# A change to a kernel

A Trainium2 kernel in raw Bass. Each change is traced through the code before it is run; then its result is given, and at the end why.

## The inputs

From the reference program:

~~~python
D_MODEL = 2048
BATCH = 1
SEQ = 256
DEPTH = 1
CHUNK = 64
N_MIXERS = 4
CONV_KERNEL = 31
LN_EPS = 1e-5
RWKV_HEAD_DIM = 64
RWKV_HEADS = D_MODEL // RWKV_HEAD_DIM
DECAY_LORA = 96
AAA_LORA = 96
GATE_LORA = 256
GN_EPS = 64e-5
SHORT_KERNEL = 3
FOX_HEAD_DIM = 128
FOX_HEADS = D_MODEL // FOX_HEAD_DIM
Q_BLOCK = 128
D_FF = 4 * D_MODEL
RMS_EPS = 1e-6
D_MIX = D_MODEL
D_POOL = D_MIX // 2
POOL_WINDOWS = (2, 4, 8, 16)
N_POOL_GROUPS = len(POOL_WINDOWS)
POOL_GROUP = D_POOL // N_POOL_GROUPS
D_ATTN = D_MIX - D_POOL
N_HEADS = 8
HEAD_DIM = D_ATTN // N_HEADS
IDX_HEADS = 16
IDX_DIM = 64
INDEXER_SCALE = (IDX_HEADS * IDX_DIM) ** -0.5
MAX_TOPK = 256
N_BUCKETS = 32
MAX_DISTANCE = 128
PEER_HEADS = 8
PEER_KEYS = 128
N_EXPERTS = PEER_KEYS * PEER_KEYS
PEER_QDIM = 256
PEER_HALF = PEER_QDIM // 2
PEER_TOPK = 16
PEER_CHUNK = 128
ALPHA = (2 * DEPTH) ** 0.25
BETA = (8 * DEPTH) ** -0.25
NEG_INF = -1e30
D_IN = sum(SPLIT_SIZES)
_drawn_inputs = setup_inputs
def setup_inputs(seed=0):
    out = dict(first_inputs(seed))
    for name, value in second_inputs(seed + 1).items():
        if name != "x":
            out[name + "_2"] = value
    return out
def setup_inputs(seed=0):
    import zlib
    import numpy as np
    out = dict(_drawn_inputs(seed))
    spreads = {}
    factors = {'norm1_g': 3.041,
     'cc_b_in': 3.117,
     'cc_ln_g': 2.944,
     'cc_ln_b': 3.298,
     'ln2_b_2': 2.79,
     'norm2_g': 3.358,
     'cc_dw_b': 3.354,
     'cc_b_out': 3.996}
    for name, (base, spread) in spreads.items():
        noise = np.random.default_rng([zlib.crc32(name.encode()), seed]).standard_normal(out[name].shape)
        drawn = base * np.exp(spread * noise) if base else spread * noise
        out[name] = __import__('jax').numpy.asarray(drawn.astype(out[name].dtype))
    for name, factor in factors.items():
        out[name] = (out[name] * factor).astype(out[name].dtype)
    return out
~~~

## The kernel

This version passes the check below. Parts that the changes do not touch are left out, as marked.

~~~python
from contextlib import ExitStack
import concourse.bass as bass
from concourse import mybir
F32 = mybir.dt.float32
F32R = mybir.dt.float32r
U32 = mybir.dt.uint32
ACT = mybir.ActivationFunctionType
ALU = mybir.AluOpType
AX = mybir.AxisListType.X
P = 128
TOK = 256
NT = TOK // P
D = 2048
KT = D // P
D_FF = 4 * D
TAPS = 31
PAD = TAPS - 1
PE_TAPS, LAST_TAPS = 2, 11
CONV_STEPS = 2 * (TAPS - PE_TAPS + 2)
LAST_STEPS = 2 * (TAPS - LAST_TAPS + 1)
LN_EPS, RMS_EPS = 1e-5, 1e-6
ALPHA = 2 ** 0.25
HEADS = 8
IDX_HEADS = 16
IDX_DIM = 64
IDX_SCALE = (IDX_HEADS * IDX_DIM) ** -0.5
TOPK = 64
NEG = -1e30
TAKEN = -3e38
WINDOWS = (2, 4, 8, 16)
BUCKETS = 32
PEER_HEADS = 8
PEER_TOPK = 16
KEYS = 128
SLOTS = PEER_HEADS * PEER_TOPK
RING = 8
DENSE = 1344
CUTS = (0, 512, 1024, DENSE)
PIECES = len(CUTS) - 1
EARLY = CUTS[2]
REST = D - DENSE
V_SLOTS = 5
V_ROWS = 6
G_IN, G_OUT, G_MLP, G_PROJ, G_MIX, G_QRY, G_END = 0, 8, 12, 44, 54, 58, 62
SUBS = 8
PARTS = 4
PART = TOK // 2 // PARTS
HALF = SLOTS // 2
SHARE = HALF // PARTS
PART_ROWS = ("s0 s1 s2 s3 r0 r1 r2 r3 " * 2
             + "s0 s1 s2 s3 x1 x2 r2 r3 " * 2
             + "s0 s1 s2 s3 x1 x2 x3 s0 s1 s2 s3 x1 x2 x3 x4 s0 "
# ... lines 53 to 59 stand in the diff
C_ID, C_ONE, C_IOTA, C_CAUSAL, C_CNT, C_HOT, C_ALPHA, C_END = 0, 128, 256, 384, 896, 1920, 2304, 2432
V_N1, V_N2, V_FIN, V_BV, V_BG, V_DWB, V_LNG, V_LNB, V_BOUT, V_L1G, V_L1B, V_PSC, V_END = (
    0, 16, 32, 48, 64, 80, 96, 112, 128, 144, 160, 176, 184)
PROJ_ORDER = (8, 9, 0, 1, 4, 5, 2, 3, 6, 7)
CHOSEN = ((0, 0, 0), (0, 0, 1), (0, 1), (0, 2), (1, 0, 0), (1, 0, 1), (0, 3), (1, 1), (1, 2), (1, 3))
SCORED = ((0, 0, 0), (1, 0, 0), (0, 0, 1), (1, 0, 1), (0, 1), (1, 1), (0, 2), (1, 2), (0, 3), (1, 3))
def build(nc, a, out):
    with ExitStack() as ctx:
        def sem(name):
            return ctx.enter_context(nc.semaphore(name))
        def at(name, offset, shape, dtype=F32):
            return nc.alloc_sbuf_tensor_at(name, [shape[0], *shape[1:]], dtype, offset=offset)
        KB = 1024
        base = (nc.sbuf_base + 63) // 64 * 64
        o_x, o_t, o_ah, o_al = base, base + 16 * KB, base + 32 * KB, base + 48 * KB
        o_raw, o_hi, o_lo = base + 64 * KB, base + 96 * KB, base + 112 * KB
        o_z = base + 128 * KB
        o_c = o_z + 64 * KB
        X = at("X", o_x, [P, KT, TOK])
        T = at("T", o_t, [P, KT, TOK])
        fold = T[:, KT - 4:KT]
        A = at("A", o_ah, [P, 2, KT, TOK], F32R)
        assert o_al == o_ah + KT * TOK * 4
        A_hi, A_lo = A[:, 0], A[:, 1]
        raw = at("raw", o_raw, [P, 4, 4, 512])
        w_hi = at("w_hi", o_hi, [P, 4, 2, 512], F32R)
        w_lo = at("w_lo", o_lo, [P, 4, 2, 512], F32R)
        cst = at("cst", o_c, [P, C_END])
        o = o_c + C_END * 4
        VT = at("VT", o, [P, V_END]); o += V_END * 4
        dwT = at("dwT", o, [P, KT, 32]); o += KT * 32 * 4
        mean_sb = at("mean_sb", o, [P, TOK]); o += TOK * 4
        root = at("root", o, [P, TOK]); o += TOK * 4
        rstd = at("rstd", o, [P, TOK]); o += TOK * 4
        rb = at("rb", o, [BUCKETS, HEADS]); o += 64
        warm = at("warm", o, [P, 8]); o += 64
        assert o <= nc.sbuf_usable_end, (o, nc.sbuf_usable_end)
        ident = cst[:, C_ID:C_ID + P]
        ones = cst[:, C_ONE:C_ONE + P]
        alpha_id = cst[:, C_ALPHA:C_ALPHA + P]
        xnat = at("xnat", o_z + 16 * KB, [P, NT, D])
        xsc = at("xsc", o_z + 32 * KB, [P, NT, D])
        dwn = at("dwn", o_z + 56 * KB, [P, D // 4])
        vecs = at("vecs", o_al + 8 * KB, [P, 2, P])
        rbB = at("rbB", o_z + 44 * KB, [BUCKETS, HEADS, P])
        xstat = at("xstat", o_al + 13 * KB, [P, NT, 8])
        brow = at("brow", o_z + 32 * KB, [P, HEADS, 384])
        Z = at("Z", o_z, [P, KT, TOK])
        B = at("B", o_z + 16 * KB, [P, 2, KT, TOK], F32R)
        B_hi, B_lo = B[:, 0], B[:, 1]
        upad = at("upad", o_z + 48 * KB, [P, 2, PAD + TOK])
        sig = at("sig", o_z + 51 * KB, [P, 2, TOK])
        diag = at("diag", o_z + 53 * KB, [P, 2, LAST_TAPS, P])
        relu = at("relu", o_z + 48 * KB, [P, 4, TOK])
        sq = at("sq", o_z + 52 * KB, [P, 4, TOK])
        tile_sum = at("tile_sum", o_z + 56 * KB, [P, TOK])
        rstd2 = at("rstd2", o_z + 57 * KB, [P, TOK])
        xsq = at("xsq", o_z + 58 * KB, [P, 4, TOK])
        proj = at("proj", o_z, [P, 40, TOK])
        wt = at("wt", o_z + 48 * KB, [P, KT, IDX_DIM + IDX_HEADS])
        twice = at("twice", o_z + 54 * KB, [IDX_DIM, 2, IDX_DIM])
        kw = at("kw", o_z + 55 * KB, [IDX_DIM + IDX_HEADS, TOK])
        BT = at("BT", o_z + 40 * KB, [P, HEADS, TOK])
        kidx = at("kidx", o_z + 58 * KB, [P, TOK])
        widx = at("widx", o_z + 59 * KB, [P, NT, IDX_HEADS])
        score = at("score", o_z + 59 * KB + 256, [P, TOK])
        work = at("work", o_z + 60 * KB + 256, [P, TOK])
        keep = at("keep", o_z + 61 * KB + 256, [P, NT, TOK])
        top8 = at("top8", o_z + 63 * KB + 256, [P, 8])
        stat = at("stat", o_z + 63 * KB + 512, [P, 2, HEADS])
        shift = at("shift", o_z + 62 * KB, [P, 2, TOK])
        mix_sum = at("mix_sum", o_z + 56 * KB, [P, TOK])
        L = (at("L0", o_z + 32 * KB, [P, HEADS, P]), at("L1", o_z + 48 * KB, [P, HEADS, TOK]))
        pT = (at("pT0", o_z + 36 * KB, [P, HEADS, P]), at("pT1", o_t, [P, 2 * HEADS, P]))
        poolw = at("poolw", o_t, [P, 4, 2, 256])
        pbuf = at("pbuf", o_t + 8 * KB, [P, 2, 2, 16 + TOK])
        vnat = at("vnat", o_t + 8 * KB, [P, NT, HEADS * P])
        qh = at("qh", o_z, [P, KT // 2, TOK])
        wq_spare = (at("wq_t", o_t, [P, 8, 512]), at("wq_z1", o_z + 8 * KB, [P, 4, 512]), at("wq_z2", o_z + 24 * KB, [P, 4, 512]))
        def query_weight(g, k):
# ... lines 140 to 160 left out
        eid = at("eid", o, [P, NT, SLOTS], U32); o += KB
        o_gate = o
        gate = at("gate", o, [P, NT, SLOTS]); o += KB
        dots = at("dots", o, [P, NT, SLOTS]); o += KB
        gelu = at("gelu", o, [P, NT, SLOTS]); o += KB
        coef = at("coef", o, [P, NT, SLOTS]); o += KB
        eijs = at("eijs", o, [P, NT, 2, SLOTS]); o += 2 * KB
# ... lines 168 to 184 left out
        part_coef = at("part_coef", o_z + 16 * KB - 512, [P, SLOTS])
# ... lines 186 to 219 left out
        bank = [psum(f"bank{m}") for m in range(4)]
# ... lines 221 to 231 left out
        consts_in, cst2_in, rows_in = sems("consts_in", "cst2_in", "rows_in")
# ... lines 233 to 252 left out
        subk_in, subT_ps, subT_ok, hn_ps, hn_ok = sems("subk_in", "subT_ps", "subT_ok", "hn_ps", "hn_ok")
# ... lines 254 to 270 left out
        turned_ps, turned_ok, pe_dot_ps, pe_dot_ok = cst2_in, brow_out, rows_in, consts_in
        TURNED_PS, TURNED_OK, PE_DOT_PS, PE_DOT_OK = 16, 16, 32, 16 * 11
        rowT = at("rowT", o_t, [P, 2, D])
        turn_banks = (bank[0], bank[1], bank[3], misc[0])
        def pe_dot(n):
            return (bank[2], misc[1], misc[2], misc[3])[(n - len(PE_ROWS)) % 4][:, 0:P]
# ... lines 277 to 298 left out
        def _(sp):
# ... lines 300 to 360 left out
            sp.wait_ge(row_used, RING + NT * SLOTS)
# ... lines 362 to 375 left out
        def _(pool):
# ... lines 377 to 398 left out
            def gather(table, t, first, n):
                with pool.Fori(0, n // (2 * RING)) as r:
                    for half in range(2):
                        nc.gpsimd.tensor_copy(ering[:, half, :],
                                              eid[:, t, bass.ds((2 * r + half) * RING + first % SLOTS, RING)]
# ... lines 404 to 411 left out
            def shared_rounds(first, n):
                for N in range(first, first + n):
                    nc.gpsimd.tensor_copy(ering[:, N % 2, :], eid[:, 0, N * RING:N * RING + RING]).then_inc(ering_ok, 1)
                    pool.wait_ge(ering_ok, N + 1)
                    for j in range(RING):
                        pool.wait_ge(row_used, N * RING + j + 1)
                        if (N - 1, j) in PE_ROWS:
                            pool.wait_ge(turned_ps, TURNED_PS + 4 * (PE_ROWS.index((N - 1, j)) + 1))
# ... lines 420 to 422 left out
            for t in range(NT):
                pool.wait_ge(bank_done[3], G_END if t else G_QRY)
                for h in range(2):
                    pool.wait_ge(eid_ok, CHOSEN.index((t, 0, h)) + 1)
                    gather(a["peer_u"][0], t, t * SLOTS + h * SLOTS // 8, SLOTS // 8)
                for g in range(1, 2 if t else 4):
# ... lines 429 to 431 left out
                    else:
                        gather(a["peer_u"][0], t, t * SLOTS + g * SLOTS // 4, SLOTS // 4)
            pool.wait_ge(eid_ok, len(CHOSEN) + 1)
            for n, name in enumerate(PART_ROWS):
                N = SLOTS + HALF + n
# ... lines 437 to 446 left out
                pool.wait_ge(row_used, RING + max([N - RING] + [SLOTS + HALF + m for m in before]) + 1)
# ... lines 448 to 458 left out
            def value_experts(Q, half, t):
                nc.gpsimd.tensor_copy(ering[:, half, :], eid[:, t, bass.ds((Q - t * (SLOTS // RING)) * RING, RING)]
                                      ).then_inc(vring_ok, 1)
                pool.wait_ge(vring_ok, Q + 1)
            V_FIRST = NT * SLOTS // RING
            pool.wait_ge(row_used, RING + NT * SLOTS)
            value_experts(0, 0, 0)
            value_rows(V_FIRST, 0, 0, V_ROWS)
            pool.wait_ge(mat_ok, 2 + 2 * SLOTS // 4)
# ... lines 468 to 470 left out
            pairs = SLOTS // RING // 2
# ... lines 472 to 477 left out
        def _(pe):
# ... lines 479 to 761 left out
                    pe.wait_ge(bank_free[3], G_QRY + 2)
                score(misc[t], t, 0, 2)
            def second_head():
                pe.wait_ge(bank_free[0], G_QRY + 2)
                pe.wait_ge(bank_free[1], G_QRY + 2)
                pe.wait_ge(hn_ok, 4)
                for t in range(NT):
                    score(misc[2 + t], t, 2, 2)
            def key_scores(g):
                def work():
                    pe.wait_ge(bank_free[3], G_QRY + g + 2)
                    pe.wait_ge(hn_ok, 4)
                    if g != 2:
                        pe.wait_ge(key_ok, SCORED.index((1, g - 2) if g == 3 else (1, 0, 1)) + 1)
                    for t in range(NT):
                        score(misc[2 * (g % 2) + t], t, 4 * g, 4)
                return work
            def head_0_queries(t):
                banks = (bank[0], bank[1]) if t == 0 else (bank[2], bank[3])
                for m in range(2):
                    pe.wait_ge(bank_free[2 * t + m], G_QRY + 1)
                for k in range(KT):
                    if t and k == 4:
                        first_head(0)
                    pe.wait_ge(n_out["ln1"], k + 1)
                    pe.wait_ge(raw_in[k // 4], (G_QRY + 9) * 16)
                    for m in range(2):
                        last = nc.tensor.matmul(banks[m][:, 0:P], raw[:, k // 4, k % 4, m * P:(m + 1) * P],
                                                X[:, k, t * P:(t + 1) * P], start=(k == 0), stop=(k == KT - 1))
                        if k == KT - 1:
                            last.then_inc(bank_done[2 + m] if t else fq_ps, 1)
            def head_1_queries(m):
                pe.wait_ge(fq_ok, FQ_OK + m + 1)
                for k in range(KT):
                    last = nc.tensor.matmul(bank[m][:, 0:TOK], raw[:, k // 4, k % 4, (2 + m) * P:(3 + m) * P], X[:, k, :],
                                            start=(k == 0), stop=(k == KT - 1))
                    if m == 1 and k % 2 and k < KT - 1:
                        last.then_inc(sub_used, 1)
                last.then_inc(bank_done[m], 1)
            def queries(g, hooks):
                for s in range(SUBS):
                    if s in hooks:
                        hooks[s]()
                    if g % 2 == 0:
                        pe.wait_ge(raw_in[s // 2], (G_QRY + 10) * 16)
                    elif s == 0:
                        pe.wait_ge(wq_t_in, 16 + 16 * (g // 2 + 1))
                    elif s == 4:
                        pe.wait_ge(wq_z_in, 64 + 32 * (g // 2 + 1))
                    for m in range(4):
                        if s == 0:
                            pe.wait_ge(bank_free[m], G_QRY + g + 1)
                        for k in range(2):
                            kt = 2 * s + k
                            last = nc.tensor.matmul(bank[m][:, 0:TOK],
                                                    query_weight(g, kt)[:, m * P:(m + 1) * P],
                                                    X[:, kt, :], start=(kt == 0), stop=(kt == KT - 1))
                        if s == SUBS - 1:
                            last.then_inc(bank_done[m], 1)
            subkeys_turned()
            head_0_queries(0)
            head_0_queries(1)
            first_head(1)
            head_1_queries(0)
            pe.wait_ge(key_ok, SCORED.index((1, 0, 0)) + 1)
            tokens_turned(0)
            head_1_queries(1)
            second_head()
            queries(1, {})
            for g in range(2, 4):
                queries(g, {2: key_scores(g - 1)})
            key_scores(3)()
            tokens_turned(4)
            pe.sem_inc(quad_ps, 2)
            pe.sem_inc(piece_used, 2 * PIECES)
            def turn_keys(t):
                pe.wait_ge(eid_ok, CHOSEN.index((t, 3)) + 1)
                for k in range(2):
                    last = nc.tensor.transpose(misc[t][:, k * P:(k + 1) * P], eijs[:, t, k, :], ident)
                last.then_inc(keyT_ps, 1)
            acc = ((bank[0], bank[1], misc[0]), (bank[2], bank[3], misc[1]))
            def turn_weights():
                pe.wait_ge(coef_ok, 1)
                pe.wait_ge(pe_dot_ok, PE_DOT_OK + 2)
                nc.tensor.transpose(misc[2][:, 0:P], coef[:, 0, :], ident).then_inc(coefT_ps, 1)
            def alpha_tokens(t):
                for c in range(PIECES):
                    last = nc.tensor.matmul(acc[t][c][:, 0:CUTS[c + 1] - CUTS[c]], alpha_id,
                                            hnat[:, t, CUTS[c]:CUTS[c + 1]], start=True, stop=False)
                last.then_inc(alpha_ps, 1)
            def part_tokens(q):
                for c in range(4):
                    pe.wait_ge(hn_ok, 9 + max(4 * q + c - 1, 0))
                    nc.tensor.matmul((bank[2], misc[1])[c % 2][:], pick[:, q, :], hnat[:, 1, 512 * c:512 * c + 512],
                                     start=True, stop=True).then_inc(hn_ps, 1)
            def to_parts(src, at_col, n):
                pe.wait_ge(half_ok, n)
                for q in range(PARTS):
                    last = nc.tensor.matmul(bank[3][:, at_col + q * HALF:at_col + (q + 1) * HALF], pick[:, q, :], src,
                                            start=True, stop=True)
                last.then_inc(half_ps, 1)
            def part_weights(q):
                pe.wait_ge(coef_ok, 3 + q)
                pe.wait_ge(mat_ok, 2 + min(TOK // 2 // 4 + q * PART // 4, EARLY_STEPS + 1))
                nc.tensor.matmul(misc[2][:, 0:PART], coef[:, 1, :], ident[:, q * PART:(q + 1) * PART], start=True, stop=False)
                nc.tensor.matmul(misc[2][:, 0:PART], part_coef[:], stack[:], start=False, stop=True).then_inc(coefT_ps, 1)
            def quads(first, rounds):
                with pe.Fori(first, first + rounds) as r:
                    for h in range(2):
                        q = 2 * r + h
                        if 2 * first < EARLY_STEPS:
                            pe.wait_ge(oh_ok, 13 * q + 13)
                        else:
                            pe.wait_ge(oh_ok, 5 * q + (8 * EARLY_STEPS + 5))
                        pe.wait_ge(mat_ok, q + 1)
                        for i in range(4):
                            last = nc.tensor.matmul(misc[2 + h][:, i * P:(i + 1) * P], hot[:, h, 1, i, :],
                                                    hot[:, h, 0, i, :], start=True, stop=True)
                        last.then_inc(quad_ps, 1)
            def row_turned(n):
                r, j = PE_ROWS[n]
                pe.wait_ge(row_in[j], 16 * r + 16)
                for c in range(4):
                    if n:
                        pe.wait_ge(turned_ok, TURNED_OK + 4 * (n - 1) + c + 1)
                    for i in range(4):
                        d = slice((4 * c + i) * P, (4 * c + i + 1) * P)
                        last = nc.tensor.transpose(turn_banks[c][:, i * P:(i + 1) * P], row(0, j)[:, d], ident)
                    last.then_inc(turned_ps, 1)
            def row_dots(n):
                if n >= 4:
                    r, j = PE_ROWS[n - 4]
                    pe.wait_ge(row_used, RING + (r + 1) * RING + j + 1)
                for k in range(KT):
                    if k % 4 == 0:
                        pe.wait_ge(turned_ok, TURNED_OK + 4 * n + k // 4 + 1)
                    last = nc.tensor.matmul(pe_dot(n), rowT[:, n % 2, k * P:(k + 1) * P], X[:, k, 0:P],
                                            start=(k == 0), stop=(k == KT - 1))
                last.then_inc(pe_dot_ps, 1)
            for m in range(4):
                pe.wait_ge(bank_free[m], G_END + 1)
            pe.wait_ge(hn_ok, 8)
            for n, (r, j) in enumerate(PE_ROWS):
                row_turned(n)
                row_dots(n)
            pe.wait_ge(turned_ok, TURNED_OK + 4 * len(PE_ROWS))
            turn_keys(0)
            pe.wait_ge(row_used, RING + (SLOTS // RING - 1) * RING)
            part_tokens(0)
            pe.wait_ge(key_neg_ok, 1)
            alpha_tokens(0)
            turn_weights()
            quads(0, 8)
            to_parts(eid_half[:], 0, 1)
            quads(8, 8)
            to_parts(gate[:, 1, HALF:SLOTS], 256, 2)
            pe.wait_ge(hn_ok, 13)
            turn_keys(1)
            pe.wait_ge(keyT_ok, 1)
            part_tokens(1)
            for q in range(2):
                part_weights(q)
                part_tokens(2 + q)
                if q:
                    pe.wait_ge(half_ok, 3)
                    pe.wait_ge(hn_ok, 9 + 4 * PARTS)
                    alpha_tokens(1)
# ... lines 929 to 935 left out
            pe.wait_ge(mat_ok, 2 + 2 * SLOTS // 4)
# ... lines 937 to 958 left out
        def _(act):
# ... lines 960 to 1277 left out
            for g in range(1, 4):
                if g > 1:
                    group_scores(g - 1)
                for m in range(4):
                    query_out(g, m)
            group_scores(3)
            tokens_out(4)
            def hot_quad(t, r, h):
                q, first = 2 * r + (h + 32 * t), 8 * r + 4 * h
                act.wait_ge(quad_ps, q + 1)
                act.sem_inc(passed, 1)
                for k in range(2):
                    for i in range(4):
                        nc.scalar.activation(hot[:, h, k, i, :], cst[:, C_IOTA:C_IOTA + KEYS], ACT.Abs,
                                             bias=neg_key[:, k, bass.ds(first + i, 1)]).then_inc(oh_ok, 1)
                act.wait_ge(oh_ok, 13 * q + 8)
                act.sem_inc(passed, 1)
                nc.scalar.activation(hot[:, h], hot[:, h], ACT.Relu, bias=cst[:, C_IOTA + 1:C_IOTA + 2], scale=-2.0
                                     ).then_inc(oh_ok, 1)
                act.wait_ge(oh_ok, 13 * q + 9)
                act.sem_inc(passed, 1)
                for i in range(4):
                    nc.scalar.activation(hot[:, h, 0, i, :], hot[:, h, 0, i, :], ACT.Copy,
                                         scale=coefT[:, t, bass.ds(first + i, 1)]).then_inc(oh_ok, 1)
            def weights_out(t, q, r, h):
                act.wait_ge(quad_ps, 2 * r + (h + 8 * q + 32 * t + 3))
                act.sem_inc(passed, 1)
                nc.scalar.copy(wmat[:, t * PARTS + q, :, bass.ds(8 * r + 4 * h, 4)].rearrange("p i n -> p n i"),
                               misc[2 + h][:].rearrange("p (n i) -> p n i", n=4)).then_inc(mat_ok, 1)
            def part_quads(t, q, more):
                with act.Fori(0, 4 if more else 3) as r:
                    for h in range(2):
                        weights_out(t, q, r, h)
                        hot_quad(t, r + (4 * q + 1), h)
                if not more:
                    for h in range(2):
                        weights_out(t, q, 3, h)
            def weigh(t, first, end):
                act.wait_ge(row_used, RING + SLOTS * t + end)
                nc.scalar.activation(gelu[:, t, first:end], dots[:, t, first:end], ACT.Gelu).then_inc(gelu_ok, 1)
            def part_gelu(q):
                weigh(1, HALF + q * SHARE, HALF + (q + 1) * SHARE)
            def part_coefT(q):
                act.wait_ge(coefT_ps, 2 + q)
                nc.scalar.copy(coefT[:, 1, q * PART:(q + 1) * PART], misc[2][:, 0:PART]).then_inc(coefT_ok, 1)
            def part_tokens_out(q):
                for c in range(4):
                    act.wait_ge(hn_ps, 8 + 4 * q + c + 1)
                    nc.scalar.copy(hpart[q % 2][:, 512 * c:512 * c + 512], (bank[2], misc[1])[c % 2][:]).then_inc(hn_ok, 1)
            def keys_out(t):
                act.wait_ge(keyT_ps, t + 1)
                nc.scalar.mul(neg_key[:], misc[t][:, 0:2 * P].rearrange("p (s n) -> p s n", s=2), -1.0).then_inc(key_neg_ok, 1)
                if t:
                    nc.scalar.copy(keyT[:], misc[t][:, 0:2 * P].rearrange("p (s n) -> p s n", s=2)).then_inc(keyT_ok, 1)
                act.wait_ge(key_neg_ok, t + 1)
            def soft(t):
                act.wait_ge(gcen_ok, t + 1)
                nc.scalar.activation(gate[:, t, :], gate[:, t, :], ACT.Exp).then_inc(gexp_ok, 1)
            def value_high(i, cols):
                if cols.start == 0:
                    act.wait_ge(v_in[i % V_SLOTS], 16 * (i // V_SLOTS) + 32)
                    act.wait_ge(piece_used, PIECES * i + 2)
                nc.scalar.copy(v_hi[i % 2][:, cols], v_raw[:, i % V_SLOTS, cols]).then_inc(vhi_ok, 1)
            def weights_high(i):
                act.wait_ge(piece_used, PIECES * i + 3)
                nc.scalar.copy(g_hi[:, i % 2].rearrange("p t (q n) -> p (t q) n", q=PARTS), wmat[:, :, i, :]).then_inc(ghi_ok, 1)
            def row_turned_out(n):
                if n >= 2:
                    act.wait_ge(pe_dot_ps, PE_DOT_PS + n - 1)
                for c in range(4):
                    act.wait_ge(turned_ps, TURNED_PS + 4 * n + c + 1)
                    nc.scalar.copy(rowT[:, n % 2, 512 * c:512 * c + 512], turn_banks[c][:]).then_inc(turned_ok, 1)
            for n, (r, j) in enumerate(PE_ROWS):
                if (r, j) == (SOFT_AT, 3):
                    act.wait_ge(eid_ok, CHOSEN.index((0, 3)) + 1)
                    nc.scalar.copy(pick[:].rearrange("p q (b n) -> p q b n", b=PARTS),
                                   ident.rearrange("p (q n) -> p q n", q=PARTS)
                                   .unsqueeze(2).broadcast_to([P, PARTS, PARTS, PART])).then_inc(hn_ok, 1)
                    soft(0)
                    load_table(ACT.Gelu, 6)
                row_turned_out(n)
            keys_out(0)
            part_tokens_out(0)
            act.wait_ge(pe_dot_ok, PE_DOT_OK + 2)
            weigh(0, 0, SLOTS)
            act.wait_ge(coefT_ps, 1)
            nc.scalar.copy(coefT[:, 0, :], misc[2][:, 0:P]).then_inc(coefT_ok, 1)
            act.sem_inc(mat_ok, 2)
            act.wait_ge(coefT_ok, 1)
            for h in range(2):
                hot_quad(0, 0, h)
            for q in range(3):
                part_quads(0, q, True)
            soft(1)
            load_table(ACT.Gelu, 4)
            part_quads(0, 3, False)
            keys_out(1)
            weigh(1, 0, HALF)
            act.wait_ge(eid_ok, len(CHOSEN))
            part_tokens_out(1)
            for q in range(2):
                part_gelu(q)
                part_coefT(q)
                part_tokens_out(2 + q)
                act.wait_ge(coefT_ok, 2 + q)
                for h in range(2):
                    hot_quad(1, 4 * q, h)
                part_quads(1, q, False)
            part_gelu(2)
            early, late = slice(0, EARLY), slice(EARLY, DENSE)
            act.wait_ge(row_used, RING + last_use("x2") + 1)
            value_high(0, early)
            value_high(0, late)
            part_coefT(2)
            part_gelu(3)
            for h in range(2):
                weights_out(1, 2, 0, h)
            part_coefT(3)
            for q in range(2, 4):
                with act.Fori(1 if q == 2 else 0, 4) as r:
                    for h in range(2):
                        weights_out(1, q, r, h)
            act.wait_ge(mat_ok, 2 + 2 * SLOTS // 4)
            weights_high(0)
            for i in range(1, 4):
                value_high(i, early)
                weights_high(i)
                value_high(i, late)
            act.wait_ge(coefT_ps, 2 + PARTS)
            nc.scalar.copy(coef[:, 1, :], misc[3][:, 0:P]).then_inc(coefT_ok, 1)
            for i in range(4, KEYS):
                value_high(i, early)
                weights_high(i)
                value_high(i, late)
            load_table(ACT.Sqrt, 5)
            for t in range(NT):
                act.wait_ge(var_ok, t + 1)
                nc.scalar.activation(fstat[:, t, 3:4], fstat[:, t, 2:3], ACT.Sqrt).then_inc(rt_ok, 1)
        @block.vector
        def _(dve):
            step = Steps(dve, dve_step)
            V = nc.vector
            def over_tiles(tile, n):
                return tile.unsqueeze(1).broadcast_to([P, n, tile.shape[1]])
            def normalise(n, src, sums, pair, scaled, low):
                def less_rest(c):
                    first, end = CHUNKS[c]
                    tiles = src[:, first:end, :]
                    step(V.tensor_tensor(tiles, tiles, over_tiles(pair[:, 0, :], end - first), ALU.add))
                dve.wait_ge(n_meansb[n], 3)
                less_rest(0)
                dve.wait_ge(n_var[n], 1)
                V.scalar_tensor_tensor(rstd[:], sums[:, 0:TOK], LN_EPS, pair[:, 1, :], ALU.add, ALU.subtract
                                       ).then_inc(n_eps[n], 1)
                less_rest(1)
                dve.wait_ge(n_root[n], 1)
                step(V.reciprocal(rstd[:], root[:]))
                scaled(0)
                scaled(1)
                for c in range(2, len(CHUNKS)):
                    less_rest(c)
                    low(c - 2)
                    scaled(c)
                for c in range(len(CHUNKS) - 2, len(CHUNKS)):
                    low(c)
            def reciprocal_root(n, ps, eps, done):
                dve.wait_ge(done, 1)
# ... lines 1445 to 1764 left out
            def heads_of(g, head):
                return (1, 2 * g + sum(head)) if head else (2, 2 * g)
# ... lines 1767 to 1819 left out
            rounds = SLOTS // RING
            def pe_row_dot(n, done):
                r, j = PE_ROWS[n]
# ... lines 1823 to 1826 left out
            def expert_dots(t, first, n, j_first=0, j_end=RING):
                for r in range(first, first + n):
                    N = r + t * rounds
                    for j in range(j_first, j_end):
                        if t == 0 and (r - 1, j) in PE_ROWS:
                            pe_row_dot(PE_ROWS.index((r - 1, j)), (row_used, 1) if (r, j) in PE_ROWS else (pe_dot_ok, 1))
                        elif t == 0 and (r, j) in PE_ROWS:
                            dve.wait_ge(row_used, RING + r * RING + j)
                            dve.sem_inc(row_used, 1)
                        if t == 0 and (r, j) in PE_ROWS:
# ... lines 1837 to 1843 left out
            def part_dots(q, first, n):
                dve.wait_ge(hn_ok, 9 + 4 * (q + 1))
                for i in range(q * SHARE + first, q * SHARE + first + n):
                    N = SLOTS + HALF + i
# ... lines 1848 to 1851 left out
            def membership():
                step(V.tensor_reduce(member[:], ident.rearrange("p (b n) -> p b n", b=PARTS), AX, ALU.add), hold=False)
                step(V.tensor_reduce(stack[:], ident.rearrange("p (b n) -> p n b", b=PARTS), AX, ALU.add), hold=False)
                step(V.memset(coef[:, 1, HALF:SLOTS], 0.0), hold=False)
                step(V.memset(part_coef[:], 0.0))
                V.tensor_scalar(rest[:], hnat[:, :, DENSE:D], ALPHA, None, ALU.mult).then_inc(rest_ok, 1)
            def experts_to_parts():
                step(V.scalar_tensor_tensor(eid_half[:], eijs[:, 1, 0, HALF:SLOTS], float(KEYS), eijs[:, 1, 1, HALF:SLOTS],
# ... lines 1860 to 1889 left out
            def part_coefficients(q):
# ... lines 1891 to 1893 left out
                V.tensor_tensor(part_coef[:, HALF:SLOTS].rearrange("p (b s) -> p b s", b=PARTS), part_gate[:, q],
# ... lines 1895 to 1904 left out
            def gathered(n):
                j, N, t = n % RING, NT * rounds + n // RING, n // SLOTS
                dve.wait_ge(row_in[j], 16 * N + 16)
                dve.wait_ge(row_used, N * RING + (RING + j))
                V.scalar_tensor_tensor(rest[:, t, :], vrow[j], coef[:, t, n % SLOTS:n % SLOTS + 1],
# ... lines 1910 to 1931 left out
            coefficients(0, SLOTS)
# ... lines 1933 to 2001 left out
            dve.wait_ge(row_used, (NT + 2) * (SLOTS // RING) * RING + RING)
# ... lines 2003 to 2051 left out
~~~

## The check

Each version is built for the chip and then run in the instruction-level simulator with its race detector on. The run must end, and the outputs must be finite and agree with the reference within bounds. A version can fail by a data race, a semaphore race, a deadlock, NaN or inf, wrong values, a read of memory that it has not written, or a refusal by the build. The simulator fills memory that was never written with NaN and refuses most reads of bytes that still belong to an earlier tile.

## Change 1, to the kernel above

~~~diff
--- before.py
+++ after.py
@@ -53,7 +53,7 @@
              + "s1 s2 s3 x1 x2 x3 x4 s0 s1 s2 s3 x1 x3 x4 s0 s1").split()
 EARLY_STEPS = TOK // 2 // 4 + 2 * PART // 4
 SOFT_AT = 10
-PE_ROWS = [(r, j) for r in range(4, SLOTS // RING - 1) for j in (3, 5, 7) if (r, j) != (4, 3) and (j != 5 or r in (6, 8, 10, 12))]
+PE_ROWS = [(r, j) for r in range(4, SLOTS // RING - 1) for j in (3, 5, 7) if (r, j) not in ((4, 3), (4, 5))]
 SHIFT_TILES = 12
 TO_MEAN = -KT / SHIFT_TILES
 CHUNKS = ((0, 2), (2, 4), (4, 8), (8, 12), (12, 16))
~~~

### Trace

1. One hunk. `PE_ROWS` gains every j = 5 row for r = 5..14 except r = 4; before, j = 5 held only for r = 6, 8, 10, 12. It touches every index `n`, the bank rotation in `pe_dot` (bank[2], misc[1..3]), `rowT`, and the semaphores `turned_ps/ok`, `pe_dot_ps/ok` and `row_used`.

2. The list by hand: `SLOTS // RING` = 16, so r runs 4..14. Before: j=3 gives 10 rows, j=5 gives 4, j=7 gives 11, so 25. After: 10+10+11 = 31. The start is (4,7)=0, (5,3)=1, (5,5)=2, (5,7)=3, (6,3)=4. The end is (13,7)=27, (14,3)=28, (14,5)=29, (14,7)=30. (10,3) is still listed, so the `SOFT_AT` branch on the scalar engine still runs.

3. Is `row_used` still one count per row? In `expert_dots`, if (r-1,j) is listed and (r,j) is too, `pe_row_dot` increments `row_used`. If only (r,j) is listed, `dve.sem_inc(row_used, 1)` does. Row (5,5) takes the second path, (6,5)..(14,5) the first, and (15,5) increments `pe_dot_ok`. The ordinary dot that counts an unlisted row stands in left-out lines. Iteration (r,j) thus ends at 8 + 8r + j + 1, as `row_dots` assumes.

4. Can the new density deadlock? With three rows a round, n=(r,3) waits for the dot of (r-2,7), read at iteration (r-1,7); n=(r,5) waits for iteration (r,3), n=(r,7) for (r,5). First trip, n=4=(6,3): waits for iteration (5,7), which reads row 0. Middle trip, n=(9,5): waits for (9,3), which needs only dot (8,3) and earlier rows. Last trip, n=30: waits for row 26 = (13,5), read at (14,5). Each dependence points backward. The gather of round N waits for `turned_ps` of (N-1,j), also earlier, and `row_turned_out(n)` waits only for dots n-2. No cycle appears in the printed lines.

5. `pe_dot_ok` count: listed-then-unlisted iterations were (7,5), (9,5), (11,5), (13,5), (15,3), (15,7), six; now (15,3), (15,5), (15,7), three. The waits ask for `PE_DOT_OK + 2`. The passing six against 2 is explained by `weigh` also waiting for `row_used` 8+128, raised by a later Vector instruction on the same queue. The new value 2 now falls after (15,5). No wait starves.

6. Start of the rotation: `(n - 31) % 4` gives n=0 misc[1], n=1 misc[2], n=2 misc[3], n=3 bank[2]. Before, n=0 had misc[3]. Could an earlier score still be read there? `row_dots(0)` waits for `turned_ok`, raised by the scalar engine after `group_scores(3)` and `tokens_out(4)` in its program. The body of `group_scores` is left out, so this stays unsettled in detail; the same four banks were reused before.

7. End of the rotation: n=27 (13,7) in bank[2], n=28 (14,3) in misc[1], n=29 (14,5) in misc[2], n=30 (14,7) in misc[3]. Before, n=21 (13,3) had bank[2], n=22 (13,7) misc[1], n=23 (14,3) misc[2], n=24 (14,7) misc[3].
Who reuses them next? After the loop: `turn_keys(0)` on misc[0], then `pe.wait_ge(row_used, RING + (SLOTS // RING - 1) * RING)` = 8 + 120 = 128, then `part_tokens(0)`, whose matmuls write `(bank[2], misc[1])[c % 2][:]`.
Value 128 is iteration (14,7), by step 3. Before, misc[1] held (13,7), read at (14,7): just covered. Now misc[1] holds (14,3), read by `pe_row_dot` only at iteration (15,3), after (15,0), (15,1) and (15,2). That is not covered by 128.

8. Does another wait close it? `part_tokens(0)` at c=1 waits for `hn_ok` 9 + max(0,0) = 9, which the scalar engine reached with the `pick` copy at `SOFT_AT`. `turn_keys(0)` waits for `eid_ok` 7, met by the time round 12 is gathered. The wait for `turned_ok` concerns `rowT` copies, not the Vector read. `pe_dot_ok` is waited for only later, in `turn_weights`. So the c=1 matmul, `start=True`, overwrites columns 0..511 of misc[1], including the 128 columns of row (14,3), with nothing ordering it behind the Vector read. The Trainium skill's page "PSUM — Partial Sum Buffer" says such a PE write beside a Vector read of one bank and quadrant is a collision that must be semaphore-guarded by bank.

9. Remaining banks: bank[2] holds (13,7), read at (14,7), covered by 128. misc[2] is rewritten in `turn_weights` after `pe_dot_ok` +2, which is (15,5), covering (14,5). misc[3] is first written by `quads`, behind `oh_ok`, which the scalar engine raises after `weigh(0, 0, SLOTS)`.

10. Weighing: the misc[1] conflict is certain from the wait values, since no wait orders the matmul with the Vector read at (15,3). A wrong dot for slot (14,3) could follow, but the unordered access is met first. The forecast is a data race on misc[1] between `part_tokens(0)` and the Vector read of row (14,3).

Verdict before the run: it fails with a data race (chance of passing: 4 in 100).

### Result

The version failed with a data race.

~~~text
PsumBankConflict: PSUM bank conflict (core 0): DVE READ(misc1) and the earlier PE WRITE(misc1) both use PSUM bank 5, partitions 0-31, and nothing orders them: the earlier instruction is PE instruction #10226 and engine DVE is only synchronized with PE instructions through #10158.
Prior Instruction I-8801 :  PE Matmult wait:S[hn_ok]>=9 out=[dt.float32@misc1_set:[[512, 128], [1, 512]]] in=[dt.float32@hnat_105_set+2560:[[4096, 128], [1, 512]], dt.float32@pick_131_set:[[512, 128], [1, 128]]] start_tensor_calc=True stop_tensor_calc=True tile_size=(128, 128) tile_position=(0, 0)  update:S[hn_ps]++1
Current Instruction I-19771 : DVE TENSOR_TENSOR_REDUCE wait:S[rows_in]>=61 out=[dt.float32@misc1_set:[[512, 128], [1, 128]], dt.float32@dots_123_set+115:[[256, 128], [1, 1]]] in=[dt.float32@misc1_set:[[512, 128], [1, 128]], dt.float32@cst_55_set:[[2432, 128], [1, 128]], 0, 1] isa_opcode=174 verify=True op_name=TENSOR_TENSOR_REDUCE rd1_en=True subdim=0 shape=CustomDveShape.TTSS imm2=0.0 row=1 perf_max=0 stateful=False 
~~~

## Trying a fix

Steps 7 and 8 found this: the PE write is `part_tokens(0)` at c=1 (`hn_ok` 9); the DVE read, `rows_in` 61 = 32 + 29, is n=28, row (14,3), in misc[1]. The first `pe_dot_ok` count, at (15,3), supplies the missing order.

~~~diff
--- before.py
+++ after.py
@@ -908,4 +908,5 @@
             turn_keys(0)
             pe.wait_ge(row_used, RING + (SLOTS // RING - 1) * RING)
+            pe.wait_ge(pe_dot_ok, PE_DOT_OK + 1)
             part_tokens(0)
             pe.wait_ge(key_neg_ok, 1)
~~~

Iteration (15,3) reads misc[1] and raises `pe_dot_ok` for the first time, so the matmul now follows that read; bank[2] keeps its wait for 128. All PE rows are already issued, so the read needs nothing behind the new wait and no deadlock is expected. Later increments come from the Vector queue after the counted one. The risk left is a second fault in later, left-out lines. Chance of passing: 88 in 100.

The patched version passed the check.

The run confirms that the added wait orders `part_tokens(0)` behind the read of (14,3), and that no second fault shows in the simulator; the patched version was not run on a chip. That the dot itself raises `pe_dot_ok` rests on the left-out body of `pe_row_dot`. The patch cures the fault and keeps all 31 rows. It gives up an overlap: the c = 0 write to bank[2], for which 128 sufficed, now waits too.

## Why change 1 failed

The deciding rule is the one that the Trainium skill states on its page on PSUM: a PE write and a Vector access must be semaphore-guarded by bank × quadrant. In the kernel that passed first, misc[1] held (13,7) last, read at (14,7), so 128 sufficed. A run on the chip could go wrong: the write can replace the unread products, or collide with the read and corrupt it (not run).

The trace in hindsight. The forecast and its cause were right. Steps 7 and 8 decided it, and both hold: the first found the bank and the count that falls short, the second named the matmul that the message prints.

Step 1 overstates the hunk: it adds six rows, j = 5 for r = 5, 7, 9, 11, 13 and 14, and (4,7) and (5,3) keep the indices 0 and 1. Step 4 says that `row_turned_out(n)` waits only for dots n-2, but it also waits for `turned_ps` of row n, raised by `row_turned(n)`; this adds no cycle. The recount gives 25 and 31 rows, and three `pe_dot_ok` counts after the change, as written.

Step 6 rested on the left-out body of `group_scores`, which does not decide the case. The failing run stopped at misc[1] and did not test the end of the rotation for misc[2] and misc[3] in step 9. The patched version keeps the same 31 rows and banks and passed, which agrees with steps 4, 5, 6 and 9.

To carry over. When a change alters the length of a list whose index picks a rotating PSUM bank, recompute which entry each bank holds last and compare its final read with the count awaited by the bank's next writer.
